# A change to a kernel

A Trainium2 kernel in Tile. Each change is traced through the code before it is run; then its result is given, and at the end why.

## The inputs

From the reference program:

~~~python
D_MODEL = 2048
BATCH = 1
SEQ = 256
DEPTH = 2
EPS = 1e-6
D_A = D_MODEL // 2
CONV_WIDTH = 31
D_B = D_MODEL // 2
CHUNK = 128
HEAD_DIM_B = 128
N_HEADS_B = D_B // HEAD_DIM_B
D_IN_AB = 2 * D_A + 2 * D_B
POOL_WINDOWS = (2, 4, 8, 16)
N_POOL_GROUPS = len(POOL_WINDOWS)
D_POOL_GROUP = D_MODEL // N_POOL_GROUPS
D_FF = -(-8 * D_MODEL // (3 * 256)) * 256
N_MOD = 6
N_EVEN = (DEPTH + 1) // 2
N_ODD = DEPTH // 2
kernel_name = "hybrid_conv_gmlp_pool_adaln_trunk"
_first_inputs = setup_inputs
_narrow_inputs = setup_inputs
~~~

The reference program's inputs, by name, type and shape:

~~~text
x: float32 [1, 256, 2048]
c: float32 [1, 2048]
ada_w: float32 [2, 2048, 12288]
ada_b: float32 [2, 12288]
norm_mix_g: float32 [2, 2048]
norm_ffn_g: float32 [2, 2048]
ab_w_in: float32 [1, 2048, 4096]
a_conv_w: float32 [1, 31, 1024]
a_conv_b: float32 [1, 1024]
a_norm_g: float32 [1, 1024]
a_norm_b: float32 [1, 1024]
b_norm_g: float32 [1, 1024]
b_norm_b: float32 [1, 1024]
b_w_s: float32 [1, 8, 128, 128]
b_bias: float32 [1, 8, 128]
ab_w_out: float32 [1, 2048, 2048]
pool_w: float32 [1, 4, 512, 512]
pool_scale: float32 [1, 2048]
ffn_w1: float32 [2, 2048, 5632]
ffn_w3: float32 [2, 2048, 5632]
ffn_w2: float32 [2, 5632, 2048]
final_g: float32 [2048]
~~~

## The kernel

This version passes the check below. Parts that the changes do not touch are left out, as marked.

~~~python
from contextlib import ExitStack
import concourse.bass as bass
import concourse.tile as tile
from concourse import mybir
from concourse.masks import make_identity
from concourse._compat import with_exitstack
F32 = mybir.dt.float32
F32R = mybir.dt.float32r
AF = mybir.ActivationFunctionType
ALU = mybir.AluOpType
PSUM = bass.MemoryType.PSUM
P = 128
D = 2048
KT = D // P
T = 256
NB = T // P
DFF = 5632
DH = D // 2
HT = DH // P
CW = 31
# ... lines 21 to 26 stand in the diff
    def __init__(self, ctx, tc, ins, out):
        self.ctx, self.tc, self.nc = ctx, tc, tc.nc
        self.i, self.out = ins, out
        self.bg = []
        self.credit = 0.0
        self.late = []
        def pool(name, bufs, **kw):
            return ctx.enter_context(tc.tile_pool(name=name, bufs=bufs, **kw))
# ... lines 35 to 43 stand in the diff
        self.mmp = pool("mmp", 4, space=PSUM)
        self.tpp = pool("tpp", 2, space=PSUM)
        self.adap = pool("adap", 1, space=PSUM)
        self.msp = pool("msp", 1, space=PSUM)
    def consts(self):
        nc, c = self.nc, self.cpool
# ... lines 50 to 52 left out
        rows = {}
# ... lines 54 to 64 left out
        put("a_b", i["a_norm_b"].rearrange("l (k p) -> (l k) p", p=P), HT)
        put("b_bias", i["b_bias"].rearrange("l h t -> (l h) t"), HT)
        self.x = []
        for b in range(NB):
            xb = self.xpool.tile([P, D], F32, name=f"x{b}")
            nc.sync.dma_start(out=xb, in_=i["x"][0, b * P : (b + 1) * P, :])
            self.x.append(xb)
        self.ident = c.tile([P, P], F32, name="ident")
# ... lines 73 to 99 stand in the diff
        return t
    def split(self, raw, h):
        nc = self.nc
        hi = self.hip.tile([P, 2, 512], F32R, name="hi", tag="hi")
        lo = self.lop.tile([P, 2, 512], F32R, name="lo", tag="lo")
        part = raw[:, 2 * h : 2 * h + 2, :]
# ... lines 106 to 132 stand in the diff
        self.tick()
    def banks(self):
        return [self.mmp.tile([P, 512], F32, name=f"mm{b}", tag="mm") for b in range(NB)]
    def tick(self):
        self.credit += self.rate
        while self.credit >= 1.0 and self.bg:
            self.credit -= 1.0
            self.step()
        if not self.bg:
            self.credit = 0.0
    def step(self):
        try:
            next(self.bg[0])
        except StopIteration:
            self.bg.pop(0)
            if self.bg:
                self.step()
    def finish(self, gens):
        while any(g in self.bg for g in gens):
            self.step()
        self.credit = 0.0
    def add(self, *gens):
        self.bg.extend(gens)
# ... lines 156 to 237 stand in the diff
    def rstd(self, b):
        nc = self.nc
        s = self.wk.tile([P, 1], F32, name="s", tag=f"s{b}")
        nc.vector.tensor_reduce(s, self.ss[b], axis=mybir.AxisListType.X, op=ALU.add)
        m = self.wk.tile([P, 1], F32, name="m", tag=f"m{b}")
        nc.vector.tensor_scalar(m, s, 1.0 / D, EPS, op0=ALU.mult, op1=ALU.add)
        r = self.wk.tile([P, 1], F32, name="r", tag=f"r{b}")
        nc.gpsimd.tensor_tensor(r, m, self.mhalf, op=ALU.pow)
# ... lines 246 to 252 stand in the diff
            nc.tensor.transpose(ps[:, a, :], xr[:, P * a : P * a + P], self.ident)
        return ps
    def act_tiles(self, b, q):
        hi = self.apool.tile([P, 4, P], F32R, name=f"ah{b}{q}")
        lo = self.apool.tile([P, 4, P], F32R, name=f"al{b}{q}")
        return hi, lo
# ... lines 259 to 281 stand in the diff
        for a in range(4):
            nc.tensor.transpose(ps[:, a, :], src[:, P * a : P * a + P], self.ident)
        nc.scalar.copy(hi, ps)
# ... lines 285 to 291 stand in the diff
        if squares:
            self.sumsq(b, q)
    def mixer_ab(self):
        nc, i = self.nc, self.i
        with ExitStack() as s:
# ... lines 297 to 305 stand in the diff
            bg, bb = bgb[:, :DH], bgb[:, DH:]
            raw = self.rawp.tile([P, 4, 512], F32, name="raw", tag="raw")
            ws = raw[:, :2, :].rearrange("p a (h s) -> p (a h) s", s=P)
            nc.sync.dma_start(out=ws, in_=i["b_w_s"][0].rearrange("h t s -> t h s"))
            cwr = raw[:, 2:, :].rearrange("p a n -> p (a n)")
            nc.sync.dma_start(out=cwr[:CW, :], in_=i["a_conv_w"][0])
            nc.gpsimd.affine_select(
                out=ws, in_=ws, compare_op=ALU.is_ge, fill=0.0, base=0,
                pattern=[[0, HT], [-1, P]], channel_multiplier=1,
            )
            for hh in range(2):
                ps = self.tpp.tile([P, 4, P], F32, name="tp", tag="tp")
                for a in range(4):
                    nc.tensor.transpose(ps[:, a, :], ws[:, 4 * hh + a, :], self.ident)
                nc.vector.tensor_copy(wcT[:, 4 * hh : 4 * hh + 4, :], ps)
                ps = self.tpp.tile([P, 4, P], F32, name="tp", tag="tp")
                for a in range(4):
                    k = 4 * hh + a
                    nc.tensor.transpose(ps[:, a, :CW], cwr[:CW, k * P : k * P + P], self.ident[:CW, :CW])
# ... lines 325 to 340 stand in the diff
                    at = self.wk.tile([P, 512], F32, name="at", tag="hm")
                    nc.vector.tensor_tensor(at, sg, pv[b], op=ALU.mult)
                    def post(at=at, q=q, b=b):
                        ps = self.tpp.tile([P, 4, P], F32, name="tp", tag="tp")
                        for a in range(4):
# ... lines 346 to 353 stand in the diff
                            src = aT[:, k, j : j + T]
                            if j == 0:
                                nc.vector.tensor_scalar(
                                    co[:, k, :], src, cw[:, k, 0:1], self.col("conv_b", k),
                                    op0=ALU.mult, op1=ALU.add,
                                )
                            else:
                                nc.vector.scalar_tensor_tensor(
# ... lines 362 to 375 stand in the diff
                    nc.scalar.copy(v[b][:, 512 * q : 512 * q + 512], pv[b])
            for b in range(NB):
                st = self.wk.tile([P, 2, nc.vector.BN_STATS_DIM], F32, name="st", tag="st")
                for q in range(2):
                    nc.vector.bn_stats(out=st[:, q, :], in_=v[b][:, 512 * q : 512 * q + 512])
                mv = self.wk.tile([P, nc.vector.BN_AGGR_DIM], F32, name="mv", tag="mv")
                nc.vector.bn_aggr(out=mv, in_=st)
# ... lines 383 to 390 left out
                    ps = self.tpp.tile([P, 4, P], F32, name="tp", tag="tp")
# ... lines 392 to 400 left out
            mixT = [[None] * NB for _ in range(4)]
            for q in range(2):
                pu = proj(D + 512 * q)
                for b in range(NB):
                    bo = self.wk.tile([P, 512], F32, name="bo", tag="hm")
                    nc.vector.tensor_tensor(bo, v[b][:, 512 * q : 512 * q + 512], pu[b], op=ALU.mult)
                    mixT[2 + q][b] = self.mix_tiles(b, 2 + q)
                    self.late.append(lambda bo=bo, t=mixT[2 + q][b]: self.to_act(bo, *t))
            w_out = i["ab_w_out"][0]
# ... lines 410 to 424 stand in the diff
            mean = p.tile([P, T], F32, name="mean")
            nc.scalar.mul(mean, ms, 1.0 / DH)
            sq = p.tile([P, HT, T], F32, name="sq", tag="v")
# ... lines 428 to 440 stand in the diff
                )
            for q in range(2):
                for b in range(NB):
                    hi, lo = self.mix_tiles(b, q)
                    self.split_act(co[:, 4 * q : 4 * q + 4, b * P : (b + 1) * P], hi, lo)
                    mixT[q][b] = (hi, lo)
            out_half(0)
    def mix_tiles(self, b, q):
# ... lines 449 to 580 stand in the diff
def trunk_kernel(ctx: ExitStack, tc: tile.TileContext, ins, out):
    Trunk(ctx, tc, ins, out).run()
_INS = [
    "x", "c", "ada_w", "ada_b", "norm_mix_g", "norm_ffn_g", "ab_w_in", "a_conv_w", "a_conv_b",
    "a_norm_g", "a_norm_b", "b_norm_g", "b_norm_b", "b_w_s", "b_bias", "ab_w_out", "pool_w",
    "pool_scale", "ffn_w1", "ffn_w3", "ffn_w2", "final_g",
# ... lines 587 to 606 left out
~~~

## The check

Each version is built for the chip and then run in the instruction-level simulator with its race detector on. The run must end, and the outputs must be finite and agree with the reference within bounds. A version can fail by a data race, a semaphore race, a deadlock, NaN or inf, wrong values, a read of memory that it has not written, or a refusal by the build. The simulator fills memory that was never written with NaN and refuses most reads of bytes that still belong to an earlier tile. Tile gives a tile its slot at its first write; tiles of one tag take their slots in the order in which the code first writes them, while other ready work may be reordered; a deadlock over slots is found when the kernel is built.

## Change 1, to the kernel above

~~~diff
--- before.py
+++ after.py
@@ -21,6 +21,8 @@
 PADA = CW - 1
 PADC = 16
 EPS = 1e-6
+RAW, HL = 5, 4
+RATES = 1.0, 0.75, 0.5
 WINDOWS = (2, 4, 8, 16)
 SH1, SC1, G1, SH2, SC2, G2 = range(6)
 class Trunk:
@@ -35,9 +37,9 @@
         self.cpool = pool("const", 1)
         self.xpool = pool("resid", 1)
         self.apool = pool("act", 1)
-        self.rawp = pool("raw", 5)
-        self.hip = pool("whi", 3)
-        self.lop = pool("wlo", 3)
+        self.rawp = pool("raw", RAW)
+        self.hip = pool("whi", HL)
+        self.lop = pool("wlo", HL)
         self.accp = pool("acc", 1)
         self.gp = pool("gate", 2)
         self.wk = pool("work", 2)
@@ -73,27 +75,51 @@
         make_identity(nc, self.ident)
         self.ones = c.tile([P, P], F32, name="ones")
         nc.vector.memset(self.ones, 1.0)
-        self.sel = c.tile([P, 4, P], F32, name="sel")
-        nc.gpsimd.memset(self.sel, 0.0)
-        for j in range(4):
-            nc.gpsimd.memset(self.sel[32 * j : 32 * j + 1, j, :], 1.0)
         self.mhalf = c.tile([P, 1], F32, name="mhalf")
         nc.gpsimd.memset(self.mhalf, -0.5)
-        self.inv = c.tile([P, PADC], F32, name="inv")
-        for t in range(PADC):
-            nc.gpsimd.memset(self.inv[:, t : t + 1], 1.0 / (t + 1))
+        self.pick = c.tile([P, 1], F32, name="pick")
+        nc.gpsimd.memset(self.pick, 0.0)
+        for j in range(4):
+            nc.gpsimd.memset(self.pick[32 * j : 32 * j + 1, :], 1.0)
         ps = self.msp.tile([P, 512], F32, name="ps_c", tag="ms")
         nc.tensor.transpose(ps[:, :P], stage, self.ident)
         cols = c.tile([P, P], F32, name="cols")
         nc.vector.tensor_copy(cols, ps[:, :P])
         self.col = lambda name, k: cols[:, rows[name] + k : rows[name] + k + 1]
         self.cols = lambda name, k, n: cols[:, rows[name] + k : rows[name] + k + n]
+        self.adab = c.tile([P, 2, 6 * KT], F32, name="adab")
+        for l in range(2):
+            st = self.wk.tile([P, P], F32, name="st_b", tag="t", bufs=3)
+            nc.scalar.dma_start(out=st[: 6 * KT, :], in_=i["ada_b"][l].rearrange("(k p) -> k p", p=P))
+            ps = self.msp.tile([P, 512], F32, name="ps_b", tag="ms")
+            nc.tensor.transpose(ps[:, : 6 * KT], st[: 6 * KT, :], self.ident[: 6 * KT, : 6 * KT])
+            nc.vector.tensor_copy(self.adab[:, l, :], ps[:, : 6 * KT])
         self.cond = c.tile([P, KT], F32, name="cond")
         nc.scalar.activation(self.cond, self.cols("c", 0, KT), AF.Silu)
-        self.condb = c.tile([P, KT, 32], F32, name="condb")
-        nc.vector.tensor_copy(self.condb, self.cond.unsqueeze(2).to_broadcast([P, KT, 32]))
+    def bands(self, tiles):
+        nc = self.nc
+        self.band = {}
+        for w, t in zip(WINDOWS, tiles):
+            nc.gpsimd.memset(t[:, :3, :], 1.0 / w)
+            for n in range(w - 1):
+                nc.gpsimd.memset(t[:, 0, n : n + 1], 1.0 / (n + 1))
+            for part, off in ((0, 0), (1, P), (2, 0)):
+                nc.gpsimd.affine_select(
+                    out=t[:, part, :], in_=t[:, part, :], compare_op=ALU.is_ge, fill=0.0,
+                    base=w - 1 - off, pattern=[[-1, P]], channel_multiplier=1,
+                )
+                if part != 1:
+                    nc.gpsimd.affine_select(
+                        out=t[:, part, :], in_=t[:, part, :], compare_op=ALU.is_ge, fill=0.0,
+                        base=0, pattern=[[1, P]], channel_multiplier=-1,
+                    )
+                    nc.gpsimd.tensor_tensor(t[:, part, :], t[:, part, :], self.ident, op=ALU.subtract)
+            self.band[w] = t
+            ps = self.msp.tile([P, P], F32, name="ps_bs", tag="ms")
+            nc.tensor.matmul(ps, self.ones, t[:, 0, :], start=True, stop=True)
+            nc.vector.tensor_copy(t[:, 3, :], ps)
     def load_rows(self, src):
-        t = self.wk.tile([P, 512], F32, name="brow", tag="brow")
+        t = self.wk.tile([P, 512], F32, name="brow", tag="brow", bufs=1)
         self.nc.gpsimd.memset(t, 0.0)
         n = src.shape[0] // 512
         self.nc.sync.dma_start(out=t[0 : 32 * n : 32, :], in_=src.rearrange("(j n) -> j n", n=512))
@@ -106,27 +132,57 @@
         nc.scalar.copy(hi, part)
         nc.vector.tensor_tensor(lo, part, hi.bitcast(F32), op=ALU.subtract)
         return hi, lo
-    def unit(self, w, row0, col0, act, ps, first, last):
-        nc = self.nc
+    def load(self, w, row0, col0):
         raw = self.rawp.tile([P, 4, 512], F32, name="raw", tag="raw")
-        nc.sync.dma_start(
+        self.nc.sync.dma_start(
             out=raw,
             in_=w[row0 : row0 + 512, col0 : col0 + 512].rearrange("(k p) n -> p k n", p=P),
         )
+        return raw
+    def unit(self, w, row0, col0, act, ps, first, last):
+        raw = self.load(w, row0, col0)
         for h in range(2):
             hi, lo = self.split(raw, h)
-            for k in range(2):
-                kk = 2 * h + k
-                for b in range(NB):
-                    ah, al = act[b]
-                    nc.tensor.matmul(ps[b], ah[:, kk, :], hi[:, k, :], start=first and kk == 0, stop=False)
-                    nc.tensor.matmul(ps[b], al[:, kk, :], hi[:, k, :], start=False, stop=False)
-            for k in range(2):
-                kk = 2 * h + k
-                for b in range(NB):
-                    nc.tensor.matmul(
-                        ps[b], act[b][0][:, kk, :], lo[:, k, :], start=False, stop=last and kk == 3
-                    )
+            for b in range(NB):
+                self.products(hi, lo, h, act, b, ps, first)
+            for b in range(NB):
+                self.products_lo(hi, lo, h, act, b, ps, last)
+        self.after_unit()
+    def products(self, hi, lo, h, act, b, ps, first):
+        nc = self.nc
+        for k in range(2):
+            kk = 2 * h + k
+            nc.tensor.matmul(ps[b], act[b][0][:, kk, :], hi[:, k, :], start=first and kk == 0, stop=False)
+            nc.tensor.matmul(ps[b], act[b][1][:, kk, :], hi[:, k, :], start=False, stop=False)
+    def products_lo(self, hi, lo, h, act, b, ps, last):
+        for k in range(2):
+            kk = 2 * h + k
+            self.nc.tensor.matmul(
+                ps[b], act[b][0][:, kk, :], lo[:, k, :], start=False, stop=last and kk == 3
+            )
+    def pair(self, w, cells, ps, first, last):
+        parts = []
+        for row0, col0, act in cells:
+            raw = self.load(w, row0, col0)
+            parts.append([self.split(raw, h) for h in range(2)])
+        for b in range(NB):
+            for u, (_, _, act) in enumerate(cells):
+                for h in range(2):
+                    hi, lo = parts[u][h]
+                    self.products(hi, lo, h, act, b, ps, first and u == 0)
+                    self.products_lo(hi, lo, h, act, b, ps, last and u == 1)
+        self.after_unit()
+        self.tick()
+    def chain(self, w, cells, ps, head=False, tail=False):
+        n, u = len(cells), 0
+        while u < n:
+            if (head and u == 0) or (tail and u == n - 2):
+                self.pair(w, cells[u : u + 2], ps, u == 0, u + 2 == n)
+                u += 2
+            else:
+                self.unit(w, *cells[u], ps, u == 0, u + 1 == n)
+                u += 1
+    def after_unit(self):
         late, self.late = self.late, []
         for f in late:
             f()
@@ -156,82 +212,149 @@
         return gens
     def mod(self, l, v, on_pe, then):
         nc = self.nc
-        br = self.load_rows(self.i["ada_b"][l, v * D : (v + 1) * D])
+        w = self.i["ada_w"][l]
         if on_pe:
             ps = self.adap.tile([P, 512], F32, name="ps_ada", tag="ada")
-        else:
-            acc = self.accp.tile([P, D], F32, name="acc", tag="acc")
-        for k in range(KT):
-            raw = self.rawp.tile([P, 4, 512], F32, name="raw", tag="raw")
-            flat = raw.rearrange("p a n -> p (a n)")
-            nc.sync.dma_start(
-                out=flat, in_=self.i["ada_w"][l, k * P : (k + 1) * P, v * D : (v + 1) * D]
-            )
-            if on_pe:
+            for k in range(KT):
+                raw = self.rawp.tile([P, 4, 512], F32, name="raw", tag="raw")
+                nc.sync.dma_start(
+                    out=raw.rearrange("p a n -> p (a n)"), in_=w[k * P : (k + 1) * P, v * D : (v + 1) * D]
+                )
                 for j in range(4):
                     nc.tensor.matmul(
-                        ps[32 * j : 32 * j + 32, :], self.condb[:, k, :], raw[:, j, :],
-                        start=k == 0, stop=k == KT - 1, skip_group_check=True,
-                    )
-            elif k == 0:
-                nc.vector.tensor_scalar(acc, flat, self.cond[:, 0:1], None, op0=ALU.mult)
-            else:
-                nc.vector.scalar_tensor_tensor(
-                    acc, flat, self.cond[:, k : k + 1], acc, op0=ALU.mult, op1=ALU.add
-                )
-            if k < KT - 1:
-                yield
-        if not on_pe:
-            ps = self.adap.tile([P, 512], F32, name="ps_ada", tag="ada")
-            for j in range(4):
-                nc.tensor.matmul(
-                    ps[32 * j : 32 * j + 32, :], self.ones[:, :32], acc[:, 512 * j : 512 * j + 512],
-                    start=True, stop=True, skip_group_check=True,
-                )
+                        ps[32 * j : 32 * j + 32, :], self.cond[:, k : k + 1].to_broadcast([P, 32]),
+                        raw[:, j, :], start=k == 0, stop=k == KT - 1, skip_group_check=True,
+                    )
+                if k < KT - 1:
+                    yield
+        else:
+            ps = None
+            for hh in range(2):
+                acc = self.accp.tile([P, DH], F32, name="acc", tag="acc")
+                for _ in self.weighed(acc, l, v * D + DH * hh):
+                    yield
+                if ps is None:
+                    ps = self.adap.tile([P, 512], F32, name="ps_ada", tag="ada")
+                for j in range(2):
+                    o = 32 * (2 * hh + j)
+                    nc.tensor.matmul(
+                        ps[o : o + 32, :], self.ones[:, :32], acc[:, 512 * j : 512 * j + 512],
+                        start=True, stop=True, skip_group_check=True,
+                    )
+                if hh == 0:
+                    yield
         rows = self.wk.tile([P, 512], F32, name="rows", tag="rows", bufs=1)
-        nc.vector.tensor_tensor(rows, ps, br, op=ALU.add)
+        nc.vector.tensor_tensor(
+            rows, ps, self.load_rows(self.i["ada_b"][l, v * D : (v + 1) * D]), op=ALU.add
+        )
         then(rows)
         yield
-    def to_cols(self, rows, dst):
-        nc = self.nc
-        ps = self.msp.tile([P, 4, P], F32, name="ps_col", tag="ms")
-        for a in range(4):
-            nc.tensor.transpose(ps[:, a, :], rows[:, P * a : P * a + P], self.ident)
-        nc.vector.tensor_copy(
-            dst.rearrange("p (j a) -> p j a", a=4), ps[:, :, 0:P:32].rearrange("p a j -> p j a")
-        )
+    def weighed(self, acc, l, col0):
+        nc = self.nc
+        for u in range(KT // 2):
+            raw = self.rawp.tile([P, 4, 512], F32, name="raw", tag="raw")
+            r2 = raw.rearrange("p (k a) n -> p k (a n)", k=2)
+            nc.sync.dma_start(
+                out=r2,
+                in_=self.i["ada_w"][l, 2 * u * P : 2 * (u + 1) * P, col0 : col0 + DH].rearrange(
+                    "(k p) n -> p k n", p=P
+                ),
+            )
+            for j in range(2):
+                k = 2 * u + j
+                if k == 0:
+                    nc.vector.tensor_scalar(acc, r2[:, j, :], self.cond[:, 0:1], None, op0=ALU.mult)
+                else:
+                    nc.vector.scalar_tensor_tensor(
+                        acc, r2[:, j, :], self.cond[:, k : k + 1], acc, op0=ALU.mult, op1=ALU.add
+                    )
+            if u < KT // 2 - 1:
+                yield
+    def mod_full(self, l, v, dst, gname=None):
+        for hh in range(2):
+            acc = self.accp.tile([P, DH], F32, name="acc", tag="acc")
+            for _ in self.weighed(acc, l, v * D + DH * hh):
+                yield
+            self.put_cols([(acc, self.ones[:, :1])], HT, l, v, HT * hh, dst, gname)
+            yield
+    def mod_cols(self, l, v, q, on_pe, dst, gname=None):
+        nc = self.nc
+        if on_pe:
+            acc = self.adap.tile([P, 512], F32, name="ps_ada", tag="ada")
+        else:
+            acc = self.accp.tile([P, 2, 512], F32, name="accq", tag="acc")
+        for u in range(4):
+            raw = self.load(self.i["ada_w"][l], 512 * u, v * D + 512 * q)
+            for j in range(4):
+                k = 4 * u + j
+                if on_pe:
+                    nc.tensor.matmul(
+                        acc[32 * j : 32 * j + 32, :], self.cond[:, k : k + 1].to_broadcast([P, 32]), raw[:, j, :],
+                        start=u == 0, stop=u == 3, skip_group_check=True,
+                    )
+                elif k < 2:
+                    nc.vector.tensor_scalar(
+                        acc[:, k, :], raw[:, j, :], self.cond[:, k : k + 1], None, op0=ALU.mult
+                    )
+                else:
+                    nc.vector.scalar_tensor_tensor(
+                        acc[:, k % 2, :], raw[:, j, :], self.cond[:, k : k + 1], acc[:, k % 2, :],
+                        op0=ALU.mult, op1=ALU.add,
+                    )
+            if u < 3:
+                yield
+        if on_pe:
+            rows = self.wk.tile([P, 512], F32, name="rows", tag="rows", bufs=1)
+            nc.scalar.copy(rows, acc)
+            parts = [(rows, self.pick)]
+        else:
+            parts = [(acc[:, n, :], self.ones[:, :1]) for n in range(2)]
+        self.put_cols(parts, 4, l, v, 4 * q, dst, gname)
+        yield
+    def put_cols(self, parts, n, l, v, k0, dst, gname):
+        nc = self.nc
+        ps = self.msp.tile([P, 512], F32, name="ps_col", tag="ms")
+        for a in range(n):
+            for u, (src, one) in enumerate(parts):
+                nc.tensor.matmul(
+                    ps[:, a : a + 1], src[:, P * a : P * a + P], one,
+                    start=u == 0, stop=u == len(parts) - 1,
+                )
+        bias = self.adab[:, l, v * KT + k0 : v * KT + k0 + n]
+        if gname is None:
+            nc.vector.tensor_tensor(dst[:, k0 : k0 + n], ps[:, :n], bias, op=ALU.add)
+        else:
+            t = self.wk.tile([P, KT], F32, name="sc", tag="sc")
+            nc.vector.tensor_tensor(t[:, :n], ps[:, :n], bias, op=ALU.add)
+            nc.vector.scalar_tensor_tensor(
+                dst[:, k0 : k0 + n], t[:, :n], 1.0, self.cols(gname, l * KT + k0, n),
+                op0=ALU.add, op1=ALU.mult,
+            )
     def to_bcast(self, rows, dst, n=4):
         nc = self.nc
         for j in range(n):
             ps = self.msp.tile([P, 512], F32, name="ps_bc", tag="ms")
-            nc.tensor.matmul(ps, self.sel[:, j, :], rows, start=True, stop=True)
+            nc.tensor.matmul(ps, self.ident[:, 32 * j : 32 * j + 1].to_broadcast([P, P]), rows, start=True, stop=True)
             nc.scalar.copy(dst[:, 512 * j : 512 * j + 512], ps)
-    def shift(self, l, v, on_pe=False):
-        col = self.cpool.tile([P, KT], F32, name=f"sh{l}{v}")
-        setattr(self, f"sh{l}{v}", col)
-        return self.mod(l, v, on_pe, lambda rows: self.to_cols(rows, col))
-    def scale(self, l, v, gname, on_pe=False):
-        col = self.cpool.tile([P, KT], F32, name=f"gs{l}{v}")
-        setattr(self, f"gs{l}{v}", col)
+    def norm_cols(self, l, sc, sh, gname, sc_pe, sh_pe):
+        self.gs = self.cpool.tile([P, KT], F32, name=f"gs{l}{sc}")
+        self.sh = self.cpool.tile([P, KT], F32, name=f"sh{l}{sh}")
+        self.parts = [
+            self.add(
+                self.mod_cols(l, sc, q, sc_pe, self.gs, gname), self.mod_cols(l, sh, q, sh_pe, self.sh)
+            )
+            for q in range(4)
+        ]
+    def bcast(self, l, v, on_pe, dst, times=None):
         def then(rows):
-            t = self.wk.tile([P, KT], F32, name="sc", tag="sc")
-            self.to_cols(rows, t)
-            self.nc.vector.scalar_tensor_tensor(
-                col, t, 1.0, self.cols(gname, l * KT, KT), op0=ALU.add, op1=ALU.mult
-            )
-        return self.mod(l, v, on_pe, then)
-    def gate(self, l, v, on_pe=False, times=None):
-        def then(rows):
-            g = self.gp.tile([P, D], F32, name="gate", tag="gate")
-            setattr(self, f"g{l}{v}", g)
             if times is not None:
                 self.nc.vector.tensor_tensor(rows, rows, self.load_rows(times), op=ALU.mult)
-            self.to_bcast(rows, g)
+            self.to_bcast(rows, dst)
         return self.mod(l, v, on_pe, then)
     def sumsq(self, b, q):
         if q == 0:
             self.ss[b] = self.wk.tile([P, 4], F32, name="ss", tag=f"ss{b}")
-        junk = self.wk.tile([P, 512], F32, name="junk", tag="junk", bufs=1)
+        junk = self.wk.tile([P, 512], mybir.dt.bfloat16, name="junk", tag="junk", bufs=1)
         self.nc.scalar.activation(
             junk, self.x[b][:, 512 * q : 512 * q + 512], AF.Square, accum_out=self.ss[b][:, q : q + 1]
         )
@@ -246,7 +369,7 @@
         return r
     def transposed(self, b, q, r):
         nc = self.nc
-        xr = self.wk.tile([P, 512], F32, name="xr", tag="xr")
+        xr = self.wk.tile([P, 512], F32, name="xr", tag="t", bufs=3)
         nc.vector.tensor_scalar(xr, self.x[b][:, 512 * q : 512 * q + 512], r, None, op0=ALU.mult)
         ps = self.tpp.tile([P, 4, P], F32, name="tp", tag="tp")
         for a in range(4):
@@ -259,23 +382,40 @@
     def split_act(self, src, hi, lo):
         self.nc.scalar.copy(hi, src)
         self.nc.vector.tensor_tensor(lo, src, hi.bitcast(F32), op=ALU.subtract)
+    def scaled(self, src, q, b, gs, sh):
+        nc = self.nc
+        h = self.wk.tile([P, 4, P], F32, name="h32", tag="h32")
+        for a in range(4):
+            k = 4 * q + a
+            nc.scalar.activation(
+                h[:, a, :], src[:, a, :], AF.Identity, scale=gs[:, k : k + 1], bias=sh[:, k : k + 1]
+            )
+        hi, lo = self.act_tiles(b, q)
+        self.split_act(h, hi, lo)
+        return hi, lo
     def normed(self, gs, sh):
-        nc = self.nc
-        r = [self.rstd(b) for b in range(NB)]
         act = [[None] * NB for _ in range(4)]
+        for b in range(NB):
+            r = self.rstd(b)
+            for q in range(4):
+                act[q][b] = self.scaled(self.transposed(b, q, r), q, b, gs, sh)
+        return act
+    def started(self, w_cols, xT, rate):
+        for b in range(NB):
+            r = self.rstd(b)
+            for q in range(4):
+                self.nc.scalar.copy(xT[b][q], self.transposed(b, q, r))
+        self.rate = 0.0
+        ps = [self.banks(), self.banks()]
+        ps.append([self.tpp.tile([P, 512], F32, name=f"mt{b}", tag="tp") for b in range(NB)])
+        act = []
         for q in range(4):
-            for b in range(NB):
-                ps = self.transposed(b, q, r[b])
-                h = self.wk.tile([P, 4, P], F32, name="h32", tag="h32")
-                for a in range(4):
-                    k = 4 * q + a
-                    nc.scalar.activation(
-                        h[:, a, :], ps[:, a, :], AF.Identity, scale=gs[:, k : k + 1], bias=sh[:, k : k + 1]
-                    )
-                hi, lo = self.act_tiles(b, q)
-                self.split_act(h, hi, lo)
-                act[q][b] = (hi, lo)
-        return act
+            self.finish(self.parts[q])
+            act.append([self.scaled(xT[b][q], q, b, self.gs, self.sh) for b in range(NB)])
+            for u, (w, col0) in enumerate(w_cols):
+                self.unit(w, 512 * q, col0, act[q], ps[u], q == 0, q == 3)
+        self.rate = rate
+        return act, ps
     def to_act(self, src, hi, lo):
         nc = self.nc
         ps = self.tpp.tile([P, 4, P], F32, name="tp", tag="tp")
@@ -285,7 +425,7 @@
         nc.vector.tensor_tensor(lo, ps, hi.bitcast(F32), op=ALU.subtract)
     def residual(self, ps, g, q, b, squares):
         nc = self.nc
-        t = self.wk.tile([P, 512], F32, name="gy", tag="gy")
+        t = self.wk.tile([P, 512], F32, name="gy", tag="t", bufs=3)
         xs = self.x[b][:, 512 * q : 512 * q + 512]
         nc.vector.tensor_tensor(t, ps, g[:, 512 * q : 512 * q + 512], op=ALU.mult)
         nc.vector.tensor_tensor(xs, xs, t, op=ALU.add)
@@ -297,9 +437,6 @@
             p = s.enter_context(self.tc.tile_pool(name="ab", bufs=1))
             aT = p.tile([P, HT, PADA + T], F32, name="aT")
             nc.gpsimd.memset(aT[:, :, :PADA], 0.0)
-            co = p.tile([P, HT, T], F32, name="co")
-            vv = p.tile([P, NB, DH], F32, name="vv", tag="v")
-            v = [vv[:, b, :] for b in range(NB)]
             wcT = p.tile([P, HT, P], F32, name="wcT")
             cw = p.tile([P, HT, 32], F32, name="cw")
             bgb = self.gp.tile([P, D], F32, name="bgb", tag="gate")
@@ -325,16 +462,23 @@
                 nc.vector.tensor_copy(cw[:, 4 * hh : 4 * hh + 4, :CW], ps[:, :, :CW])
             self.to_bcast(self.load_rows(i["b_norm_g"][0]), bg, 2)
             self.to_bcast(self.load_rows(i["b_norm_b"][0]), bb, 2)
-            act = self.normed(self.gs01, self.sh00)
             w_in = i["ab_w_in"][0]
+            xT = [
+                p.tile([P, KT, P], F32, name=f"xT{b}", tag="co" if b else "v").rearrange("p (q a) t -> p q a t", a=4)
+                for b in range(NB)
+            ]
+            act, held = self.started(
+                [(w_in, 0), (w_in, DH), (w_in, 512)], [[xT[b][:, q] for q in range(4)] for b in range(NB)],
+                RATES[0],
+            )
+            co = p.tile([P, HT, T], F32, name="co", tag="co")
+            vv = p.tile([P, NB, DH], F32, name="vv", tag="v")
+            v = [vv[:, b, :] for b in range(NB)]
             def proj(col0):
                 ps = self.banks()
-                for q in range(4):
-                    self.unit(w_in, 512 * q, col0, act[q], ps, q == 0, q == 3)
+                self.chain(w_in, [(512 * q, col0, act[q]) for q in range(4)], ps)
                 return ps
-            for q in range(2):
-                pv = proj(512 * q)
-                pg = proj(DH + 512 * q)
+            def gated(q, pv, pg):
                 for b in range(NB):
                     sg = self.wk.tile([P, 512], F32, name="sg", tag="s1")
                     nc.scalar.activation(sg, pg[b], AF.Sigmoid)
@@ -346,8 +490,12 @@
                             nc.tensor.transpose(ps[:, a, :], at[:, P * a : P * a + P], self.ident)
                         nc.scalar.copy(aT[:, 4 * q : 4 * q + 4, PADA + b * P : PADA + (b + 1) * P], ps)
                     self.late.append(post)
+            gated(0, held[0], held[1])
+            posts, self.late = self.late, []
+            pg = proj(DH + 512)
+            gated(1, held[2], pg)
+            self.late = posts + self.late
             def conv():
-                n = 0
                 for t0 in range(0, HT, 2):
                     for j in range(CW):
                         for k in (t0, t0 + 1):
@@ -362,14 +510,6 @@
                                     co[:, k, :], src, cw[:, k, j : j + 1], co[:, k, :],
                                     op0=ALU.mult, op1=ALU.add,
                                 )
-                            n += 1
-                            if n % 12 == 0:
-                                yield
-            self.conv = conv()
-            def taps(n=1):
-                for _ in range(n):
-                    next(self.conv, None)
-            self.hook = taps
             for q in range(2):
                 pv = proj(D + DH + 512 * q)
                 for b in range(NB):
@@ -410,15 +550,15 @@
             def out_half(half):
                 for n in range(4):
                     ps = self.banks()
-                    for q in (2 * half, 2 * half + 1):
-                        self.unit(w_out, 512 * q, 512 * n, mixT[q], ps, q == 2 * half, q == 2 * half + 1)
+                    self.chain(
+                        w_out, [(512 * q, 512 * n, mixT[q]) for q in (2 * half, 2 * half + 1)], ps,
+                        tail=half == 0 and n == 3,
+                    )
                     for b in range(NB):
-                        self.residual(ps[b], self.g02, n, b, half == 0)
-            self.finish([self.gen_g1])
+                        self.residual(ps[b], self.g1, n, b, half == 0)
+            self.finish(self.gen_g1)
             out_half(1)
-            for _ in self.conv:
-                pass
-            self.hook = None
+            conv()
             ms = self.msp.tile([P, T], F32, name="ps_ln", tag="ms")
             for k in range(HT):
                 nc.tensor.matmul(ms, self.ones, co[:, k, :], start=k == 0, stop=k == HT - 1)
@@ -428,13 +568,22 @@
             nc.vector.tensor_tensor(co, co, mean.unsqueeze(1).to_broadcast([P, HT, T]), op=ALU.subtract)
             for k in range(HT):
                 nc.scalar.activation(sq[:, k, :], co[:, k, :], AF.Square)
-            ms = self.msp.tile([P, T], F32, name="ps_ln", tag="ms")
-            for k in range(HT):
-                nc.tensor.matmul(ms, self.ones, sq[:, k, :], start=k == 0, stop=k == HT - 1)
-            rv = p.tile([P, T], F32, name="rv")
+            ms = self.msp.tile([P, NB], F32, name="ps_var", tag="ms")
+            for b in range(NB):
+                for k in range(HT):
+                    nc.tensor.matmul(
+                        ms[:, b : b + 1], sq[:, k, b * P : (b + 1) * P], self.ones[:, :1],
+                        start=k == 0, stop=k == HT - 1,
+                    )
+            rv = p.tile([P, NB], F32, name="rv")
             nc.vector.tensor_scalar(rv, ms, 1.0 / DH, EPS, op0=ALU.mult, op1=ALU.add)
-            nc.gpsimd.tensor_tensor(rv, rv, self.mhalf.to_broadcast([P, T]), op=ALU.pow)
-            nc.vector.tensor_tensor(co, co, rv.unsqueeze(1).to_broadcast([P, HT, T]), op=ALU.mult)
+            nc.gpsimd.tensor_tensor(rv, rv, self.mhalf.to_broadcast([P, NB]), op=ALU.pow)
+            rw = p.tile([P, NB, P], F32, name="rw")
+            nc.vector.tensor_copy(rw, rv.unsqueeze(2).to_broadcast([P, NB, P]))
+            ms = self.msp.tile([P, T], F32, name="ps_rstd", tag="ms")
+            for b in range(NB):
+                nc.tensor.matmul(ms[:, b * P : (b + 1) * P], rw[:, b, :], self.ident, start=True, stop=True)
+            nc.vector.tensor_tensor(co, co, ms.unsqueeze(1).to_broadcast([P, HT, T]), op=ALU.mult)
             for k in range(HT):
                 nc.scalar.activation(
                     co[:, k, :], co[:, k, :], AF.Silu, scale=self.col("a_g", k), bias=self.col("a_b", k)
@@ -449,132 +598,164 @@
         hi = self.apool.tile([P, 4, P], F32R, name=f"mh{b}{q}", tag=f"ah{b}{q}")
         lo = self.apool.tile([P, 4, P], F32R, name=f"ml{b}{q}", tag=f"al{b}{q}")
         return hi, lo
-    def mixer_c(self):
-        nc = self.nc
-        gs, sh = self.gs11, self.sh10
-        r = [self.rstd(b) for b in range(NB)]
-        with ExitStack() as s:
-            p = s.enter_context(self.tc.tile_pool(name="mc", bufs=2))
-            for g in range(4):
-                w = WINDOWS[g]
-                h = p.tile([P, 4, PADC + T], F32, name="hc", tag="hc")
-                nc.gpsimd.memset(h[:, :, :PADC], 0.0)
-                for b in range(NB):
-                    ps = self.transposed(b, g, r[b])
-                    for a in range(4):
-                        k = 4 * g + a
+    def mixer_c(self, gs, sh):
+        nc = self.nc
+        r = [None] * NB
+        for g in range(4):
+            w = WINDOWS[g]
+            fs = slice(512 * g, 512 * g + 512)
+            band = self.band[w]
+            h, act = [], []
+            shs = self.wk.tile([P, KT], F32, name="shs", tag="shs")
+            nc.vector.tensor_scalar(shs, sh, band[:, 3, P - 1 : P], None, op0=ALU.mult)
+            for b in range(NB):
+                if r[b] is None:
+                    r[b] = self.rstd(b)
+                t = self.wk.tile([P, 512], F32, name="xc", tag="xc", bufs=2)
+                nc.vector.tensor_scalar(t, self.x[b][:, fs], r[b], None, op0=ALU.mult)
+                h.append(t)
+                ps = self.tpp.tile([P, 4, P], F32, name="tp", tag="tp")
+                pl = self.wk.tile([P, 4, P], F32, name="h32", tag="h32")
+                for a in range(4):
+                    k = 4 * g + a
+                    for s in range(b + 1):
+                        nc.tensor.matmul(
+                            ps[:, a, :], h[s][:, P * a : P * a + P],
+                            band[:, 0 if b == 0 else 1 + s, :], start=s == 0, stop=s == b,
+                        )
+                    if b == 0:
+                        nc.scalar.activation(pl[:, a, :], ps[:, a, :], AF.Copy, scale=gs[:, k : k + 1])
+                        nc.vector.scalar_tensor_tensor(
+                            pl[:, a, :], band[:, 3, :], sh[:, k : k + 1], pl[:, a, :],
+                            op0=ALU.mult, op1=ALU.add,
+                        )
+                    else:
                         nc.scalar.activation(
-                            h[:, a, PADC + b * P : PADC + (b + 1) * P], ps[:, a, :], AF.Identity,
-                            scale=gs[:, k : k + 1], bias=sh[:, k : k + 1],
+                            pl[:, a, :], ps[:, a, :], AF.Identity,
+                            scale=gs[:, k : k + 1], bias=shs[:, k : k + 1],
                         )
-                cur, step = h, 1
-                while step < w:
-                    nxt = p.tile([P, 4, PADC + T], F32, name="sum", tag="sum")
-                    lo = 2 * step - 1
-                    nc.vector.tensor_tensor(
-                        nxt[:, :, lo:], cur[:, :, lo:], cur[:, :, lo - step : PADC + T - step], op=ALU.add
-                    )
-                    cur, step = nxt, 2 * step
-                pl = p.tile([P, 4, T], F32, name="pl", tag="pl")
-                head = p.tile([P, 4, PADC], F32, name="head", tag="head")
-                nc.vector.tensor_tensor(
-                    head[:, :, : w - 1], cur[:, :, PADC : PADC + w - 1],
-                    self.inv[:, : w - 1].unsqueeze(1).to_broadcast([P, 4, w - 1]), op=ALU.mult,
-                )
-                nc.vector.tensor_tensor(
-                    pl[:, :, : w - 1], head[:, :, : w - 1], h[:, :, PADC : PADC + w - 1], op=ALU.subtract
-                )
-                nc.vector.scalar_tensor_tensor(
-                    pl[:, :, w - 1 :], cur[:, :, PADC + w - 1 :], 1.0 / w, h[:, :, PADC + w - 1 :],
-                    op0=ALU.mult, op1=ALU.subtract,
-                )
-                act = []
-                for b in range(NB):
-                    hi, lo = self.mix_tiles(b, g)
-                    self.split_act(pl[:, :, b * P : (b + 1) * P], hi, lo)
-                    act.append((hi, lo))
-                ps = self.banks()
-                self.unit(self.i["pool_w"][0, g], 0, 0, act, ps, True, True)
-                for b in range(NB):
-                    self.residual(ps[b], self.g12, g, b, True)
-    def ffn(self, l, gen_g2):
+                hi, lo = self.mix_tiles(b, g)
+                self.split_act(pl, hi, lo)
+                act.append((hi, lo))
+            ps = self.banks()
+            self.unit(self.i["pool_w"][0, g], 0, 0, act, ps, True, True)
+            for b in range(NB):
+                self.residual(ps[b], self.g1, g, b, True)
+    def ffn(self, p, l, started, gen_g2):
         nc, i = self.nc, self.i
         w1, w3, w2 = i["ffn_w1"][l], i["ffn_w3"][l], i["ffn_w2"][l]
-        act = self.normed(getattr(self, f"gs{l}{SC2}"), getattr(self, f"sh{l}{SH2}"))
-        with ExitStack() as s:
-            p = s.enter_context(self.tc.tile_pool(name=f"ffn{l}", bufs=1))
-            nch = DFF // 512
-            groups = [range(a, min(a + 4, nch)) for a in range(0, nch, 4)]
-            for gi, grp in enumerate(groups):
-                hid = []
-                for ci, n in enumerate(grp):
-                    p1 = self.banks()
-                    for q in range(4):
-                        self.unit(w1, 512 * q, 512 * n, act[q], p1, q == 0, q == 3)
-                    s1 = []
-                    for b in range(NB):
-                        t = self.wk.tile([P, 512], F32, name="s1", tag="s1")
-                        nc.scalar.activation(t, p1[b], AF.Silu)
-                        s1.append(t)
-                    p3 = self.banks()
-                    for q in range(4):
-                        self.unit(w3, 512 * q, 512 * n, act[q], p3, q == 0, q == 3)
-                    pair = []
-                    for b in range(NB):
-                        hm = self.wk.tile([P, 512], F32, name="hm", tag="hm")
-                        nc.vector.tensor_tensor(hm, s1[b], p3[b], op=ALU.mult)
-                        hi = p.tile([P, 4, P], F32R, name=f"hh{b}{ci}")
-                        lo = p.tile([P, 4, P], F32R, name=f"hl{b}{ci}")
-                        pair.append((hi, lo))
-                        self.late.append(lambda hm=hm, hi=hi, lo=lo: self.to_act(hm, hi, lo))
-                    hid.append(pair)
-                if gi == 0:
-                    self.finish(gen_g2)
-                gate = getattr(self, f"g{l}{G2}")
-                for n in range(4):
-                    ps = self.banks()
-                    for ci, m in enumerate(grp):
-                        self.unit(w2, 512 * m, 512 * n, hid[ci], ps, ci == 0, ci == len(grp) - 1)
-                    for b in range(NB):
-                        self.residual(ps[b], gate, n, b, gi == len(groups) - 1)
+        nch = DFF // 512
+        groups = [range(a, min(a + 4, nch)) for a in range(0, nch, 4)]
+        held = {}
+        if started:
+            xT = [
+                [p.tile([P, 4, P], F32, name=f"xT{b}{q}", tag=f"hh{b}{q}") for q in range(4)]
+                for b in range(NB)
+            ]
+            act, ps = self.started([(w1, 0), (w3, 0), (w1, 512)], xT, RATES[1])
+            held = {(1, 0): ps[0], (3, 0): ps[1], (1, 1): ps[2]}
+        else:
+            act = self.normed(self.gs, self.sh)
+        def up(which, n):
+            if (which, n) in held:
+                return held.pop((which, n))
+            ps = self.banks()
+            self.chain(
+                w1 if which == 1 else w3, [(512 * q, 512 * n, act[q]) for q in range(4)], ps,
+                head=which == 1 and n == 0,
+            )
+            return ps
+        posts = []
+        for gi, grp in enumerate(groups):
+            hid = []
+            for ci, n in enumerate(grp):
+                p1 = up(1, n)
+                if n == 1:
+                    self.late = posts + self.late
+                    posts = []
+                s1 = []
+                for b in range(NB):
+                    t = self.wk.tile([P, 512], F32, name="s1", tag="s1")
+                    nc.scalar.activation(t, p1[b], AF.Silu)
+                    s1.append(t)
+                p3 = up(3, n)
+                pair = []
+                for b in range(NB):
+                    hm = self.wk.tile([P, 512], F32, name="hm", tag="hm")
+                    nc.vector.tensor_tensor(hm, s1[b], p3[b], op=ALU.mult)
+                    hi = p.tile([P, 4, P], F32R, name=f"hh{b}{ci}", tag=f"hh{b}{ci}")
+                    lo = p.tile([P, 4, P], F32R, name=f"hl{b}{ci}", tag=f"hl{b}{ci}")
+                    pair.append((hi, lo))
+                    self.late.append(lambda hm=hm, hi=hi, lo=lo: self.to_act(hm, hi, lo))
+                hid.append(pair)
+                if held:
+                    posts, self.late = self.late, []
+            if gi == 0:
+                self.finish(gen_g2)
+            elif gi == 2 and l == 0:
+                spare = "hh03", "hh13", "hl03", "hl13"
+                self.bands([p.tile([P, 4, P], F32, name=f"band{t}", tag=t) for t in spare])
+            for n in range(4):
+                ps = self.banks()
+                last = gi == len(groups) - 1
+                self.chain(
+                    w2, [(512 * m, 512 * n, hid[ci]) for ci, m in enumerate(grp)], ps,
+                    tail=last and n == 3,
+                )
+                for b in range(NB):
+                    self.residual(ps[b], self.g2, n, b, last)
+                    if last and l == 1:
+                        xs = self.x[b][:, 512 * n : 512 * n + 512]
+                        nc.vector.tensor_tensor(xs, xs, self.fg[:, 512 * n : 512 * n + 512], op=ALU.mult)
+    def gate(self):
+        return self.gp.tile([P, D], F32, name="gate", tag="gate")
     def run(self):
-        nc = self.nc
+        nc, i = self.nc, self.i
         self.ss = [None] * NB
-        self.hook = None
-        self.rate = 0.0
         self.consts()
         for b in range(NB):
             for q in range(4):
                 self.sumsq(b, q)
-        self.finish(self.add(self.scale(0, SC1, "mix_g", True), self.shift(0, SH1, True)))
-        (self.gen_g1,) = self.add(self.gate(0, G1, True))
-        pre = self.add(self.scale(0, SC2, "ffn_g"), self.shift(0, SH2))
-        self.rate = 1.0
+        self.norm_cols(0, SC1, SH1, "mix_g", True, False)
+        mix_cols = (self.gs, self.sh, self.parts)
+        self.g1 = self.gate()
+        self.gen_g1 = self.add(self.bcast(0, G1, True, self.g1))
+        self.norm_cols(0, SC2, SH2, "ffn_g", True, True)
+        ffn_cols = (self.gs, self.sh, self.parts)
+        self.gs, self.sh, self.parts = mix_cols
         self.mixer_ab()
-        self.finish(pre)
-        g2 = self.add(self.gate(0, G2))
-        nxt = self.add(
-            self.scale(1, SC1, "mix_g"), self.shift(1, SH1),
-            self.gate(1, G1, times=self.i["pool_scale"][0]),
-            self.scale(1, SC2, "ffn_g"), self.shift(1, SH2),
-        )
-        self.rate = 0.75
-        self.ffn(0, g2)
-        self.finish(nxt)
-        self.rate = 0.0
-        self.mixer_c()
-        g2 = self.add(self.gate(1, G2))
-        self.rate = 0.5
-        self.ffn(1, g2)
-        fg = self.gp.tile([P, D], F32, name="fg", tag="gate")
-        self.to_bcast(self.load_rows(self.i["final_g"]), fg)
+        self.gs, self.sh, self.parts = ffn_cols
+        self.g2 = self.gate()
+        g2 = self.add(self.bcast(0, G2, False, self.g2))
+        def cols(name):
+            return self.cpool.tile([P, KT], F32, name=name)
+        gs11, sh10, gs14, sh13 = cols("gs11"), cols("sh10"), cols("gs14"), cols("sh13")
+        with ExitStack() as s:
+            p = s.enter_context(self.tc.tile_pool(name="ffn", bufs=1))
+            self.g1 = self.gate()
+            nxt = self.add(
+                self.mod_full(1, SC1, gs11, "mix_g"), self.mod_full(1, SH1, sh10),
+                self.bcast(1, G1, False, self.g1, times=i["pool_scale"][0]),
+                self.mod_full(1, SC2, gs14, "ffn_g"), self.mod_full(1, SH2, sh13),
+            )
+            self.ffn(p, 0, True, g2)
+            self.finish(nxt)
+            self.rate = 0.0
+            self.mixer_c(gs11, sh10)
+            self.gs, self.sh = gs14, sh13
+            self.g2 = self.gate()
+            g2 = self.add(self.bcast(1, G2, False, self.g2))
+            self.fg = self.gate()
+            self.to_bcast(self.load_rows(i["final_g"]), self.fg)
+            self.rate = RATES[2]
+            self.ffn(p, 1, False, g2)
         for b in range(NB):
             r = self.rstd(b)
-            for q in range(4):
-                o = self.wk.tile([P, 512], F32, name="o", tag="xr")
-                sl = slice(512 * q, 512 * q + 512)
-                nc.vector.scalar_tensor_tensor(o, self.x[b][:, sl], r, fg[:, sl], op0=ALU.mult, op1=ALU.mult)
-                (nc.sync if q % 2 == 0 else nc.scalar).dma_start(
+            for q in range(2):
+                sl = slice(DH * q, DH * q + DH)
+                o = self.x[b][:, sl]
+                nc.vector.tensor_scalar(o, o, r, None, op0=ALU.mult)
+                (nc.sync if q == 0 else nc.scalar).dma_start(
                     out=self.out[0, b * P : (b + 1) * P, sl], in_=o
                 )
 @with_exitstack
~~~

### Trace

1. Hunks in the diff's order.
- Constants: RAW=5, HL=4, RATES. Pools: `whi` and `wlo` go from 3 to 4 slots.
- `consts`: drops `sel`, `inv`, `condb`; adds `pick`, `adab` (wk tag `t`, bufs 3; PSUM tag `ms`). New `bands`; `brow` bufs=1.
- `load`, `unit`, `products`, `pair`, `chain`, `after_unit`: matmul order; `late` runs after a unit or a pair.
- `mod`, `weighed`, `mod_full`, `mod_cols`, `put_cols`, `to_bcast`, `norm_cols`, `bcast`: tags `acc`, `ada`, `ms`, `rows`, `sc`. `junk` becomes bf16; `xr` and `gy` move to tag `t`.
- `scaled`, `normed`, `started`: `started` holds six PSUM tiles, four `mm` and two `mt` of tag `tp`.
- `mixer_ab`: `xT` under tags `v` and `co`; `co`, `vv` later; `gated`; deferred `posts`; `conv` is a plain function; variance on PE with `ps_var`, `rw`, `ps_rstd`.
- `mixer_c`: band matmuls, tags `xc`, `h32`, `shs`.
- `ffn`: `held`, `posts`, `bands` in spare tags. `run`: gate tiles, order, output in place.

2. Pools and space. PSUM: `mmp` 4, `tpp` 2, `adap` 1, `msp` 1, making 8 banks, unchanged. SBUF per partition in bytes: resid 16384, act 32768, raw 5 x 8192 = 40960, hi and lo 8 x 4096 = 32768, acc 4096, gate 16384, together 143360. Work: t 6144, brow 2048, s1 4096, hm 4096, h32 4096, rows 2048, junk 1024, xc 4096 = 27648, plus about 1000 of small tiles. Const is about 2900 without `stage`. Pool `ab`: aT 9152, wcT 4096, cw 1024, co 8192, v 8192, mean 1024, rw 1024, rv 32 = 32736. The printed sum is about 207700, against about 208 KiB = 212992 usable by the Trainium skill's SBUF page. The `ffn` pool has 16 tags of 2048 = 32768, nearly the same. Some tiles lie in lines left out (stage and part of the v normalisation), so the margin of about 5100 is not exact, but no printed line exceeds it.

3. `consts` and columns. `adab[:, l, :]` receives 96 columns from a transpose of `st[:96]`, matching 6*KT = 96. `put_cols` reads `v*KT + k0` onwards; the last is v=5, k0=12, n=4, ending at 96. `mod_cols` on PE leaves each 32-row band equal, and `pick` is one at rows 0, 32, 64, 96, so the sum counts each band once: in bounds and right. Off PE, `acc[:, k, :]` is written for k=0 and 1 before `k % 2` reads it. Closed.

4. Is `self.rate` set before the first tick? `finish` calls `step`, not `tick`; `started` sets `self.rate = 0.0` before its first `unit`. Closed.

5. Bank use in `started`, first call. `ps = [self.banks(), self.banks()]` names four `mm` tiles, exactly `mmp`'s four slots. Then `ps.append([self.tpp.tile([P, 512], F32, name=f"mt{b}", tag="tp") ...])` names mt0 and mt1. The transposes through `tp` come earlier, at the start of `started`, each freed by `nc.scalar.copy(xT[b][q], ...)`. Within q=0..3, `scaled` reads `xT` and takes no `tp` slot, and `self.late` is empty. So mt0 and mt1 get both `tp` slots at u=2, q=0, and their accumulation ends at q=3. No wait is unmet inside `started`.

6. What follows it in `mixer_ab`? `gated(0, held[0], held[1])` runs b=0 and b=1. Each writes `at = self.wk.tile([P, 512], F32, name="at", tag="hm")`. `self.wk = pool("work", 2)` and no bufs override stands on that tile, so `hm` has two slots. Call the tiles at0 and at1; they take both. Their only readers are the transposes in `post`: `nc.tensor.transpose(ps[:, a, :], at[...], self.ident)`. These are set aside by `posts, self.late = self.late, []`.

7. `pg = proj(DH + 512)` takes two `mm` slots, freed when `gated(0)` reads `held[0]` and `held[1]`. Its `after_unit` calls find `late` empty, so no post is emitted. Background steps here use `ada` and `raw`, none of tag `hm` or `tp`. Nothing here frees at0, at1, mt0 or mt1.

8. `gated(1, held[2], pg)`, b=0: Sigmoid writes `sg`, tag `s1`, whose earlier tiles were read by `gated(0)`, so that is free. Then `tensor_tensor(at, sg, pv[b])` is the first write of at2, a third `hm` tile, with `pv[0]` = mt0. It needs the release of at0 or at1.

9. Can the scheduler release at0 by moving its post forward? The post's first transpose is the first write of its own `ps = self.tpp.tile(..., tag="tp")`. Both `tp` slots belong to mt0 and mt1, and tiles of one tag are first written in code order, so this `ps` comes after them. mt0's only reader is the multiply that writes at2; mt1's is the one that writes at3.

10. The ring: multiply into at2 waits for an `hm` slot; the slot waits for the transposes of at0 or at1; those wait for a `tp` slot; that waits for mt0 or mt1 to be read; mt0 is read by the multiply into at2, and mt1 by the multiply into at3, which itself comes after at2 in tag `hm`. Each edge rests on a printed line. Reordering of ready work does not help, since none of these instructions is ready. The ring closes on every schedule.

11. Does `ffn` share it? There n=0 writes hm0 and hm1 and defers two posts. At n=1, `p1 = up(1, 1)` takes mt0 and mt1, and Silu reads them into tag `s1`, whose n=0 tiles were read already. That frees `tp` with no `hm` write. `late = posts + late` then runs in the first unit of `up(3, 1)`, ahead of the next `hm`. No ring.

12. Gate slots. bgb is written first, then layer 0's g1 and g2, then layer 1's g1; next `fg` and layer 1's g2. `fg` is written first of the last two. Layer 0's g2 is last read in `ffn(0)` and layer 1's g1 in `mixer_c`, both before. Closed.

13. `bands` at gi=2: the group is range(8, 11), ci 0..2, so `hh03`, `hh13`, `hl03`, `hl13` are idle; their gi=1 tiles are read by gi=1's w2 units, emitted before. `t[:, 3, :]` is overwritten by `ps_bs` before use. Two-block pooling uses parts 1 and 2 for b=1, as `1 + s` gives. Closed.

14. `pair` and late work: with tail on the first two cells of `out_half(0)`, n=3, `mixT[0]` and `mixT[1]` are written before. In gi=2 the pair is at n=3, after the posts of n=0. Residual order: `sumsq` reads x before the in-place multiply by `fg`, a dependence on the same tile that is tracked. Closed.

15. Broadcast stationary operands such as `self.cond[:, k : k + 1].to_broadcast([P, 32])` keep dim 0 on partitions and step 0 in the free dimension; the Trainium skill does not say a zero step is refused for weights. This stays a small doubt.

16. Weighing. The slot ring of steps 6 to 10 is certain, and slot deadlocks are found when the kernel is built, before any value is computed. The tight space sum and the zero step are only possible refusals. The forecast is a deadlock over tags `hm` and `tp` in `mixer_ab`.

Verdict before the run: it deadlocks (chance of passing: 3 in 100).

### Result

The version deadlocked.

~~~text
DeadlockException: Deadlock detected!
Tile at_1241 (needed by I-1242, InstTensorTensor from kernel.py::486) is waiting for a slot of tag 'hm' of pool 'work' (bufs=2); all of that tag's slots are held by at_1071, at_1075.
Tile tp_1283 (needed by I-1284, InstMatmult from kernel.py::490) is waiting for a slot of tag 'tp' (without tag= or offset=, a tile's tag is its name) of pool 'tpp' (bufs=2); all of that tag's slots are held by mt0_298, mt1_299.
Tile brow_7259 (needed by I-7260, InstMemset from kernel.py::123) is waiting for a slot of tag 'brow' (without tag= or offset=, a tile's tag is its name) of pool 'work' (bufs=1); all of that tag's slots are held by brow_4653.
Tile hi_2146 (needed by I-2148, InstTensorCopy from kernel.py::132) is waiting for a slot of tag 'hi' (without tag= or offset=, a tile's tag is its name) of pool 'whi' (bufs=4); all of that tag's slots are held by hi_2044, hi_2060, hi_2098, hi_2114.
Tile raw_2363 (needed by I-2364, InstDMACopy from kernel.py::137) is waiting for a slot of tag 'raw' (without tag= or offset=, a tile's tag is its name) of pool 'raw' (bufs=5); all of that tag's slots are held by raw_2144, raw_2192, raw_2241, raw_2281, raw_2329.
If the tiles on a line above must be live at the same time, raise bufs= for their tag or give some of them another tag.
  line 784, in kernel: with _tile.TileContext(nc) as tc:
~~~

## Trying a fix

Step 10 of the trace found this ring: at_1241 waits for `hm`, held by at_1071 and at_1075, while tp_1283 waits for `tp`, held by mt0_298 and mt1_299. The repair must hold the first two `at` tiles elsewhere; tag `xc` is idle until `mixer_c`.

~~~diff
--- before.py
+++ after.py
@@ -483,5 +483,5 @@
                     sg = self.wk.tile([P, 512], F32, name="sg", tag="s1")
                     nc.scalar.activation(sg, pg[b], AF.Sigmoid)
-                    at = self.wk.tile([P, 512], F32, name="at", tag="hm")
+                    at = self.wk.tile([P, 512], F32, name="at", tag="hm" if q else "xc")
                     nc.vector.tensor_tensor(at, sg, pv[b], op=ALU.mult)
                     def post(at=at, q=q, b=b):
~~~

The q=0 tiles take both `xc` slots and the q=1 tiles both `hm` slots, so mt0 and mt1 are read before any deferred post needs `tp`. The posts free `xc` and `hm` before `mixer_c` and `bo` need them. Tag `xc` already has two 2048-byte slots, so the space total stays. The remaining risk is a later fault, in slots or values, that the build never reached; it looks moderate. Chance of passing: 82 in 100.

The patched version passed the check.

The run confirms that splitting the `at` tiles over `xc` and `hm` opens the ring and that the rest passes this check; the patched version was not run on a chip. It cures the fault, keeps `held` and `posts`, adds no slot and gives up nothing. "must hold the first two `at` tiles elsewhere" is too strong: moving the last two instead would also open the ring. That `xc` is idle in left-out lines was assumed.

## Why change 1 failed

A slot is freed only after its tile's last access, and a tile takes its slot at its first write; the first half is borne out by the message's lists of held slots, the second is a rule of Tile. Before the change, projection results stayed in `mmp`, so `tp` held only short-lived tiles, and `post` ran after the next unit, ahead of the next pair of `at` tiles.

On a chip. The build stops while the instructions are being ordered, so no program exists and nothing reaches a chip.

The trace in hindsight. Steps 6 to 10 decided it: the ring over `hm` and `tp` is the one reported.

Step 3 is false in "the last is v=5, k0=12, n=4, ending at 96". `put_cols` is reached only for shifts and scales, so the largest v is `SC2` = 4; its last column range ends at 4*16 + 8 + 8 = 80. The bound still holds.

The patched version keeps the pools and the zero-step broadcast operands, so the open doubts of steps 2 and 15 are settled for build and simulator. Step 2's total could not count every tile in the lines left out. Step 11's claim that the deferral in `ffn` closes no ring is borne out, since that code is unchanged in the patched version.

To carry over. When a change holds tiles across later work or defers the last reads of others, list for each tag whose slots are all held which instruction frees one, and check that no chain of waits from this instruction, over its inputs or its output's slot, leads to a later first write in the same tag.
